# A change to a kernel

A Trainium2 kernel in Tile. Each change is traced through the code before it is run; then its result is given, and at the end why.

## The inputs

From the reference program:

~~~python
D_MODEL = 1024
BATCH = 1
SEQ = 512
DEPTH = 2
GRID_W = 64
CTX_LEN = 256
D_CONV = 512
CONV_K = 31
D_SSD = 512
SSD_HEADDIM = 64
SSD_HEADS = D_SSD // SSD_HEADDIM
SSD_GROUPS = 2
SSD_STATE = 128
SSD_CONV_K = 5
SSD_CHUNK = 128
D_BC = SSD_GROUPS * SSD_STATE
D_XBC = D_SSD + 2 * D_BC
D_MIX = D_CONV + D_SSD
D_IN = 2 * D_CONV + D_SSD + D_XBC + 2 * SSD_HEADS
MOE_GROUPS = 4
MOE_PER_GROUP = 4
N_EXPERTS = MOE_GROUPS * MOE_PER_GROUP
MOE_TOPK = 2
EXPERT_FF = 256
RMS_EPS = 1e-6
LN_EPS = 1e-5
kernel_name = "hymba_conformer_ssd_hmoe_prefix_dit"
_drawn_inputs = setup_inputs
def setup_inputs(seed: int = 0) -> dict:
    key = jax.random.key(seed)
    ks = iter(jax.random.split(key, 40))
    f32 = jnp.float32
    def nrm(shape, scale):
        return scale * jax.random.normal(next(ks), shape, f32)
    def gain(shape):
        return 1.0 + nrm(shape, 0.02)
    dt0 = jnp.exp(jax.random.uniform(next(ks), (DEPTH, 2, SSD_HEADS), f32,
                                     math.log(1e-3), math.log(1e-1)))
    return {
        "x": nrm((BATCH, SEQ, D_MODEL), 1.0),
        "c": nrm((BATCH, D_MODEL), 1.0),
        "ctx": nrm((BATCH, CTX_LEN, D_MODEL), 1.0),
        "c_ctx": nrm((D_MODEL,), 1.0),
        "w_ada": nrm((DEPTH, D_MODEL, 6 * D_MODEL), 0.5 * D_MODEL ** -0.5),
        "b_ada": nrm((DEPTH, 6 * D_MODEL), 0.02),
        "g_mix": gain((DEPTH, D_MODEL)),
        "g_ffn": gain((DEPTH, D_MODEL)),
        "w_in": nrm((DEPTH, D_MODEL, D_IN), D_MODEL ** -0.5),
        "conv_w": nrm((DEPTH, CONV_K, D_CONV), CONV_K ** -0.5),
        "conv_b": nrm((DEPTH, D_CONV), 0.02),
        "conv_ln_g": gain((DEPTH, D_CONV)),
        "conv_ln_b": nrm((DEPTH, D_CONV), 0.02),
        "ssd_conv_w": nrm((DEPTH, SSD_CONV_K, D_XBC), SSD_CONV_K ** -0.5),
        "ssd_conv_b": nrm((DEPTH, D_XBC), 0.02),
        "dt_bias": dt0 + jnp.log(-jnp.expm1(-dt0)),
        "a_log": jnp.log(jax.random.uniform(next(ks), (DEPTH, 2, SSD_HEADS), f32, 1.0, 16.0)),
        "d_skip": gain((DEPTH, SSD_HEADS)),
        "ssd_norm_g": gain((DEPTH, D_SSD)),
        "w_out": nrm((DEPTH, D_MIX, D_MODEL), D_MIX ** -0.5),
        "w_router_group": nrm((DEPTH, D_MODEL, MOE_GROUPS), D_MODEL ** -0.5),
        "b_router_group": nrm((DEPTH, MOE_GROUPS), 0.01),
        "w_router_expert": nrm((DEPTH, D_MODEL, N_EXPERTS), D_MODEL ** -0.5),
        "b_router_expert": nrm((DEPTH, N_EXPERTS), 0.01),
        "w_gate": nrm((DEPTH, N_EXPERTS, D_MODEL, EXPERT_FF), D_MODEL ** -0.5),
        "w_up": nrm((DEPTH, N_EXPERTS, D_MODEL, EXPERT_FF), D_MODEL ** -0.5),
        "w_down": nrm((DEPTH, N_EXPERTS, EXPERT_FF, D_MODEL), EXPERT_FF ** -0.5),
        "g_final": gain((D_MODEL,)),
    }
def setup_inputs(seed=0):
    import zlib
    import numpy as np
    out = dict(_drawn_inputs(seed))
    spreads = {}
    factors = {'ctx': 3.786,
     'c_ctx': 3.158,
     'g_mix': 3.989,
     'g_ffn': 3.431,
     'conv_b': 4.487,
     'conv_ln_g': 7.657,
     'conv_ln_b': 6.524,
     'ssd_conv_b': 4.738,
     'd_skip': 64.0,
     'ssd_norm_g': 6.37,
     'b_router_group': 8.0,
     'b_router_expert': 8.0,
     'g_final': 9.855}
    for name, (base, spread) in spreads.items():
        noise = np.random.default_rng([zlib.crc32(name.encode()), seed]).standard_normal(out[name].shape)
        drawn = base * np.exp(spread * noise) if base else spread * noise
        out[name] = jnp.asarray(drawn.astype(out[name].dtype))
    for name, factor in factors.items():
        out[name] = (out[name] * factor).astype(out[name].dtype)
    return out
~~~

## The kernel

This version passes the check below. Parts that the changes do not touch are left out, as marked.

~~~python
from contextlib import ExitStack
import concourse.bass as bass
import concourse.tile as tile
from concourse import mybir
from concourse.bass import ds
from concourse._compat import with_exitstack
F32 = mybir.dt.float32
F32R = mybir.dt.float32r
BF = mybir.dt.bfloat16
I32 = mybir.dt.int32
AF = mybir.ActivationFunctionType
OP = mybir.AluOpType
# ... lines 13 to 15 left out
P = 128
D = 1024
NL, NX = 512, 256
NT = NL + NX
K8 = 8
NE = 16
NH = 8
# ... lines 23 to 26 left out
def bcast(src, offset, ap):
    return bass.AP(tensor=src.tensor, offset=src.offset + offset, ap=ap)
@with_exitstack
def hybrid_kernel(ctx: ExitStack, tc: tile.TileContext, x, c, ctxt, c_ctx, w_ada, b_ada, g_mix, g_ffn,
                  w_in, conv_w, conv_b, conv_ln_g, conv_ln_b, ssd_conv_w, ssd_conv_b, dt_bias, a_log,
                  d_skip, ssd_norm_g, w_out, w_rg, b_rg, w_re, b_re, w_gate, w_up, w_down, g_final,
                  out, dbg=None, stop=None):
    nc = tc.nc
    dbg = dbg or (lambda *a: None)
    V, G, S, T = nc.vector, nc.gpsimd, nc.scalar, nc.tensor
    const = ctx.enter_context(tc.tile_pool(name="const", bufs=1))
    main = ctx.enter_context(tc.tile_pool(name="main", bufs=1))
    sml = ctx.enter_context(tc.tile_pool(name="sml", bufs=2))
    psum = ctx.enter_context(tc.tile_pool(name="psum", bufs=2, space=PSUM))
    dram = ctx.enter_context(tc.tile_pool(name="dram", bufs=1, space=DRAM))
    def mm_tile():
        return psum.tile([P, 1024], F32, name="mm")
    def tp_tile():
# ... lines 45 to 54 stand in the diff
    crow = startp.tile([16, P], F32, name="crow")
    nc.sync.dma_start(out=crow[0:8, :], in_=c[0].rearrange("(k p) -> k p", p=P))
    nc.sync.dma_start(out=crow[8:16, :], in_=c_ctx.rearrange("(k p) -> k p", p=P))
    X = load_x()
    ones = const.tile([P, P], F32, name="ones")
    V.memset(ones, 1.0)
    inv512 = const.tile([P, P], F32, name="inv512")
    V.memset(inv512, 1.0 / 512.0)
    def tri(name, pat, cm, op, dt=F32):
        t = const.tile([P, P], dt, name=name)
        G.affine_select(out=t, in_=ones, pattern=[[pat, P]], compare_op=op, fill=0.0, base=0,
                        channel_multiplier=cm)
        return t
    ident = tri("ident", 1, -1, OP.is_equal)
# ... lines 69 to 77 left out
    G.affine_select(out=sel8, in_=ones[:, 0:8].rearrange("p (j s) -> p j s", s=2),
# ... lines 79 to 82 left out
    G.affine_select(out=tmp4, in_=ones[:, 0:80].rearrange("p (j s) -> p j s", s=20),
                    pattern=[[-32, 4], [-1, 20]], compare_op=OP.is_equal, fill=0.0, base=0,
                    channel_multiplier=1)
    V.tensor_reduce(selsum, tmp4.rearrange("p j s -> p s j"), axis=AX.X, op=OP.add)
    iota128 = const.tile([P, P], F32, name="iota128")
    G.iota(iota128, pattern=[[1, P]], base=0, channel_multiplier=0, allow_small_or_imprecise_dtypes=True)
    tokid = const.tile([P, 6], F32, name="tokid")
    G.iota(tokid, pattern=[[P, 6]], base=0, channel_multiplier=1, allow_small_or_imprecise_dtypes=True)
    base16 = const.tile([P, 16], F32, name="base16")
    G.iota(base16, pattern=[[P, 16]], base=0, channel_multiplier=0, allow_small_or_imprecise_dtypes=True)
# ... lines 93 to 96 left out
    def columns(rows, n, name, pool=const):
        ps = sm_tile()
        T.transpose(ps[:, :n], rows, ident[:n, :n])
# ... lines 100 to 104 left out
    S.activation(csil, ccol, AF.Silu)
    cstat = const.tile([P, K8, 16, 2], F32, name="cstat")
    V.tensor_copy(cstat, csil.rearrange("p (s k) -> p k s", s=2)[:, :, None, :].to_broadcast([P, K8, 16, 2]))
# ... lines 108 to 110 left out
    dsk = const.tile([P, 2, 8], F32, name="dsk")
    rb = const.tile([P, 2, 20], F32, name="rb")
    wr = const.tile([P, 2, K8, 32], F32, name="wr")
# ... lines 114 to 116 left out
    def params():
        prow = main.tile([120, P], F32, name="t4", bufs=8)
        for off, n, src in ((0, 8, conv_b), (8, 8, conv_ln_g), (16, 8, conv_ln_b), (24, 16, ssd_conv_b)):
            nc.sync.dma_start(out=prow[off:off + n, :], in_=src.rearrange("l (k p) -> (l k) p", p=P))
        nc.sync.dma_start(out=prow[40:120, :], in_=ssd_conv_w.rearrange("l t (k p) -> (l t k) p", p=P))
        cwrow = main.tile([124, 2, P], F32, name="t4", bufs=8)
# ... lines 123 to 125 left out
        nc.sync.dma_start(out=dsk.rearrange("p l e -> p (l e)"), in_=bcast(d_skip, 0, [[0, P], [1, 16]]))
# ... lines 127 to 133 left out
        for rows, dst in ((prow, pcol), (cwrow[:, 0], cwcol[0]), (cwrow[:, 1], cwcol[1])):
            n = dst.shape[1]
            ps = sm_tile()
            T.transpose(ps[:, :n], rows, ident[:n, :n])
            V.tensor_copy(dst, ps[:, :n])
        S.activation(av, alog, AF.Exp)
        V.tensor_scalar(av, av, -1.0, None, op0=OP.mult)
    adad = {}
    adaT = {}
    def ada_steps(l, t):
        bt = main.tile([P, 512], F32, name="ad", bufs=3)
        nc.sync.dma_start(out=bt, in_=bcast(b_ada, l * 6144 + t * 2048, [[512, 4], [0, 32], [1, 512]]))
        gm = None
        if t != 1:
            gm = main.tile([P, 512], F32, name="ad", bufs=3)
            lo = 64 if t == 0 else 0
            V.memset(gm[64 - lo:128 - lo, :], 1.0)
            src = g_mix if t == 0 else g_ffn
            nc.sync.dma_start(out=gm[lo:lo + 64, :], in_=bcast(src, l * D, [[512, 2], [0, 32], [1, 512]]))
            V.tensor_scalar(bt[lo:lo + 64, :], bt[lo:lo + 64, :], 1.0, None, op0=OP.add)
        ps = sm_tile()
        for k in range(K8):
            w = main.tile([P, 2048], F32, name="wraw", bufs=3)
            nc.sync.dma_start(out=w, in_=w_ada[l, k * P:(k + 1) * P, t * 2048:(t + 1) * 2048])
            for j in range(4):
                T.matmul(ps[32 * j:32 * j + 32, :], cstat[:, k].rearrange("p r s -> p (r s)"),
                         w[:, j * 512:(j + 1) * 512], start=(k == 0), stop=(k == K8 - 1))
            if k < K8 - 1:
# ... lines 162 to 164 left out
        if gm is not None:
            V.tensor_mul(sb, sb, gm)
        if t == 0:
            ps = sm_tile()
            for cc in range(4):
                T.matmul(ps[:, cc * 8:cc * 8 + 8], sb[:, cc * P:(cc + 1) * P],
# ... lines 171 to 174 left out
        else:
            ad = dram.tile([P, 512], F32, name=f"ada{l}{t}")
            nc.scalar.dma_start(out=ad, in_=sb)
            adad[l, t] = ad
        yield
    queue = []
    def ada_fill(n):
        while n and queue:
            if next(queue[0], "end") == "end":
                queue.pop(0)
            else:
                n -= 1
    def shift1(l, k, s):
# ... lines 188 to 199 stand in the diff
        r = sml.tile([P, 8], F32, name="rstd")
        G.tensor_tensor(r[:, :n], ms[:, :n], mhalf[:, :n], op=OP.pow)
        return r
# ... lines 203 to 209 stand in the diff
        t = main.tile([P, 512], F32, name="t4", bufs=8)
        if mode == 0:
            V.tensor_scalar(t[:, :n], src, scale, bias, op0=OP.mult, op1=OP.add)
        else:
# ... lines 214 to 227 stand in the diff
            raw = st.enter_context(tc.tile_pool(name="rawp", bufs=1)).tile([P, K8, NT], F32, name="raw")
            for c0, c1, t0, t1, s in streams:
# ... lines 230 to 236 stand in the diff
            begin()
            params()
        else:
            begin()
        q = quarters()
        hh, hl = q[0:2], q[2:4]
        for c0, c1, t0, t1, s in streams if l else ((0, 0, 0, NT, 0),):
            for k in range(K8):
                for d0, d1, s in ((t0, t1, s),) if l else ((0, NL, 0), (NL, NT, 1)):
                    n = d1 - d0
# ... lines 247 to 253 stand in the diff
                        mode = 2 if s else 0
                    modulate(src, n, hh[k // 4][:, k % 4, d0:d1], hl[k // 4][:, k % 4, d0:d1],
                             gain1(l, k, s), shift1(l, k, s), mode)
        if raw is not None:
            st.close()
        return (lambda k, a, b: hh[k // 4][:, k % 4, a:b]), (lambda k, a, b: hl[k // 4][:, k % 4, a:b])
    def load_w(src, c0, n, extra=None):
        kper = 8 if n == P else 4
        w = n + (0 if extra is None else 16)
        ts = []
        for k0 in range(0, K8, kper):
            t = main.tile([P, kper, w], F32, name="wp", bufs=2)
            r = src[k0 * P:(k0 + kper) * P]
            nc.sync.dma_start(out=t[:, :, :n], in_=r[:, c0:c0 + n].rearrange("(k p) n -> p k n", p=P))
            if extra is not None:
                nc.sync.dma_start(out=t[:, :, n:w],
                                  in_=r[:, extra:extra + 16].rearrange("(k p) n -> p k n", p=P))
            ts.append(t)
        return ts
    def split_w(raw, eng):
        parts = []
        kper = K8 // len(raw)
        for t in raw:
            hi = main.tile([P, kper, t.shape[2]], F32R, name="t4", bufs=8)
            lo = main.tile([P, kper, t.shape[2]], F32R, name="t4", bufs=8)
            S.copy(hi, t)
            eng.tensor_sub(lo, t, hi)
            parts.append((hi, lo))
        return [(lambda k, a, b, q=q: parts[k // kper][q][:, k % kper, a:b]) for q in range(2)]
    def weights(reqs, eng):
        raw = [load_w(*reqs[0])]
        nxt = None
        for i in range(len(reqs)):
            cur = nxt if nxt is not None else split_w(raw.pop(0), eng)
            nxt = None
            if i + 1 < len(reqs):
                raw.append(load_w(*reqs[i + 1]))
                nxt = split_w(raw.pop(0), eng)
            yield cur
    def mm3(dst, k, lh, ll, rh, rl):
        T.matmul(dst, lh, rh, start=(k == 0), stop=False)
        T.matmul(dst, lh, rl, start=False, stop=False)
        T.matmul(dst, ll, rh, start=False, stop=(k == K8 - 1))
    for l in range(2):
        last = l == 1
# ... lines 299 to 306 left out
        stream = weights(reqs, G)
        first = []
        hh, hl = norm_in(l, X, lambda: first.append(next(stream)))
        if l == 0:
            queue.extend(ada_steps(*lt) for lt in ((0, 1), (0, 2), (1, 0)))
        else:
            queue.append(ada_steps(1, 2))
# ... lines 314 to 316 left out
        mixp = mix_stack.enter_context(tc.tile_pool(name=f"mix{l}", bufs=1))
        xz = main.tile([P, 2, 6, 512], F32, name="bigA")
        xs, zs = xz[:, 0], xz[:, 1]
        BT = mixp.tile([P, 2, NT], F32, name="BT")
        CT = mixp.tile([P, 2, NT], F32, name="CT")
        def vtile():
            t = mixp.tile([P, 4, NT], F32, name="v")
            return [t[:, i] for i in range(4)]
        vt = vtile()
        def proj_T(wh, wl, full):
            ps = mm_tile()
            for k in range(K8):
                for t0, t1 in ((0, NL), (NL, NT))[:2 if full else 1]:
                    mm3(ps[:, t0:t1], k, wh(k, 0, P), wl(k, 0, P),
                        hh(k, t0, t1), hl(k, t0, t1))
            return ps
        ng = NL if last else NT
        for i in range(4):
            wh, wl = first.pop() if first else next(stream)
            ps = proj_T(wh, wl, not last)
            S.activation(vt[i][:, :ng], ps[:, :ng], AF.Sigmoid)
            ada_fill(1)
            wh, wl = next(stream)
            ps = proj_T(wh, wl, not last)
            V.tensor_mul(vt[i][:, :ng], ps[:, :ng], vt[i][:, :ng])
            ada_fill(2)
        dtr = mixp.tile([P, 2, 6, 8], F32, name="dtr")
        def z_chunk(half, i, wh, wl):
            n = 272 if half == 0 else 256
            only_dt = last and i >= 4
# ... lines 347 to 350 left out
            for k in range(K8):
                mm3(ps[:, a:n], k, hh(k, i * P, (i + 1) * P), hl(k, i * P, (i + 1) * P),
                    wh(k, a, n), wl(k, a, n))
# ... lines 354 to 358 left out
        wh, wl = next(stream)
# ... lines 360 to 369 left out
        V.tensor_tensor(den, den, f96(dtr), op=OP.min)
        S.activation(u, den, AF.Exp)
        V.tensor_scalar(den, u, 2.0, None, op0=OP.add)
# ... lines 373 to 382 left out
        V.scalar_tensor_tensor(f96(dts), f96(dtr), 0.0, hn, op0=OP.max, op1=OP.add)
        V.tensor_mul(dA, dts, av[:, l].rearrange("p (d h) -> p d h", d=2)[:, :, None, :].to_broadcast([P, 2, 6, 8]))
        ps = sm_tile()
# ... lines 386 to 389 left out
        ex = mixp.tile([P, 3, 2, 6, 8], F32, name="ex")
        S.activation(ex.rearrange("p q d c h -> p (q d c h)"), ps[:, :288], AF.Exp)
        V.tensor_mul(ex[:, 1], ex[:, 1], dts)
        def t2_tile():
            return mixp.tile([P, 512], F32, name="t2", bufs=5)
        def hbc(t, d, c, n):
            return t[:, d, c, :, None].to_broadcast([P, NH, n])
        def hview(t):
            return t.rearrange("p (h q) -> p h q", h=NH)
        def xbc_tile(ct):
            wh, wl = next(stream)
            full = not (last and ct >= 6)
            ps = proj_T(wh, wl, full)
            xpt = main.tile([P, 776], F32, name="t4", bufs=8)
# ... lines 404 to 410 left out
            xa = main.tile([P, 772], F32, name="t4", bufs=8)
# ... lines 412 to 420 left out
            for t0, t1, a0 in segs:
                if ct < 4:
                    dst = xa[:, a0:a0 + t1 - t0]
                elif ct < 6:
                    dst = BT[:, ct - 4, t0:t1]
                else:
                    dst = CT[:, ct - 6, t0:t1]
                S.activation(dst, xa[:, a0:a0 + t1 - t0], AF.Silu, bias=bcol)
                if ct < 4:
                    pt = tp_tile()
                    nch = (t1 - t0) // P
                    for q in range(nch):
                        T.transpose(pt[:, q * P:(q + 1) * P], dst[:, q * P:(q + 1) * P], ident)
                    c0 = t0 // P
                    S.copy(xs[:, c0:c0 + nch, ct * P:(ct + 1) * P],
# ... lines 436 to 439 left out
        def rest():
# ... lines 441 to 443 left out
            wh, wl = next(stream)
            for i in range(6):
                z_chunk(1, i, wh, wl)
# ... lines 447 to 450 left out
        def fill(n):
            for _ in range(n):
                next(left, None)
        def tapc(k, ct):
            return cwcol[l][:, k * 4 + ct:k * 4 + ct + 1]
        acc = mixp.tile([P, 4, NT], F32, name="acc")
        def conv_lat(ct, eng):
            src, dst = vt[ct], acc[:, ct]
            eng.tensor_scalar(dst[:, :NL], src[:, :NL], tapc(15, ct), None, op0=OP.mult)
            s3 = src[:, :NL].rearrange("p (r w) -> p r w", w=64)
            d3 = dst[:, :NL].rearrange("p (r w) -> p r w", w=64)
            for k in range(31):
# ... lines 463 to 468 left out
                else:
# ... lines 470 to 472 left out
                    da, sa = dst[:, b0 * 64:b1 * 64], src[:, (b0 + o) * 64:(b1 + o) * 64]
                eng.scalar_tensor_tensor(da, sa, tapc(k, ct), da, op0=OP.mult, op1=OP.add)
        def conv_ctx(ct, eng):
            src, dst = vt[ct], acc[:, ct]
            eng.tensor_scalar(dst[:, NL:NT], src[:, NL:NT], tapc(15, ct), None, op0=OP.mult)
            for k in range(31):
# ... lines 479 to 481 left out
                a0, a1 = NL + max(0, -o), NT - max(0, o)
                eng.scalar_tensor_tensor(dst[:, a0:a1], src[:, a0 + o:a1 + o], tapc(k, ct), dst[:, a0:a1],
                                         op0=OP.mult, op1=OP.add)
        for ct in range(4):
            conv_lat(ct, V)
            if not last:
                conv_ctx(ct, V)
        def ln_steps():
            for ct in range(4):
                V.tensor_scalar(acc[:, ct, :ng], acc[:, ct, :ng], pcol[:, 4 * l + ct:4 * l + ct + 1], None, op0=OP.add)
            sq = vtile()[0]
            G.tensor_add(sq[:, :ng], acc[:, 0, :ng], acc[:, 1, :ng])
            G.tensor_add(sq[:, :ng], sq[:, :ng], acc[:, 2, :ng])
            G.tensor_add(sq[:, :ng], sq[:, :ng], acc[:, 3, :ng])
            yield
            pm = mm_tile()
            for t0, t1 in ((0, NL), (NL, NT))[:1 if last else 2]:
                T.matmul(pm[:, t0:t1], inv512, sq[:, t0:t1], start=True, stop=True)
            V.tensor_tensor(acc[:, :, :ng], acc[:, :, :ng], pm[:, None, :ng].to_broadcast([P, 4, ng]), op=OP.subtract)
            sq2 = vtile()
            for ct in range(4):
                S.activation(sq2[ct][:, :ng], acc[:, ct, :ng], AF.Square)
            for ct in (1, 2, 3):
                G.tensor_add(sq2[0][:, :ng], sq2[0][:, :ng], sq2[ct][:, :ng])
            yield
            n = ng // P
            ps = sm_tile()
            for i in range(n):
                T.matmul(ps[:, i:i + 1], sq2[0][:, i * P:(i + 1) * P], ones[:, 0:1], start=True, stop=True)
            r = rstd_of(ps, n, 512.0, LN_EPS)
            yield
            pr = mm_tile()
            for i in range(n):
                T.matmul(pr[:, i * P:(i + 1) * P], r[:, i:i + 1].to_broadcast([P, P]), ident, start=True, stop=True)
            V.tensor_mul(acc[:, :, :ng], acc[:, :, :ng], pr[:, None, :ng].to_broadcast([P, 4, ng]))
            for ct in range(4):
                S.activation(acc[:, ct, :ng], acc[:, ct, :ng], AF.Silu, scale=pcol[:, 8 + 4 * l + ct:9 + 4 * l + ct],
                             bias=pcol[:, 16 + 4 * l + ct:17 + 4 * l + ct])
            yield
        ln = ln_steps()
# ... lines 522 to 531 stand in the diff
            xw = main.tile([P, 2, 512], F32, name="t4", bufs=8)
            G.tensor_mul(v4(xw), hview(xs[:, c, :])[:, None].to_broadcast([P, 2, NH, 64]), both(ex[:, 1], c, 64))
            pt = tp_tile()
            for g in range(2):
                T.transpose(pt[:, g * P:(g + 1) * P], BT[:, g, c * P:(c + 1) * P], ident)
            Bt = t2_tile()
# ... lines 538 to 550 stand in the diff
                ln_fill()
        chain = ((4, 5, 0, 1, 2), (5, 4, 3, 2, 1))
        for i in range(1, 5):
# ... lines 554 to 566 stand in the diff
                            compare_op=OP.is_ge, fill=0.0, base=0, channel_multiplier=1)
            ps = mm_tile()
            for h in range(2):
# ... lines 570 to 579 stand in the diff
                            compare_op=OP.is_ge, fill=0.0, base=0, channel_multiplier=1)
            V.tensor_add(Kf, Kf, Kb)
# ... lines 582 to 600 stand in the diff
                         start=True, stop=True)
            V.tensor_mul(E.rearrange("p (g h) q -> p g h q", g=2), E.rearrange("p (g h) q -> p g h q", g=2),
                         pq[:, :256].rearrange("p (g q) -> p g q", g=2)[:, :, None, :].to_broadcast([P, 2, 4, P]))
# ... lines 604 to 610 stand in the diff
            ss = sml.tile([P, 8], F32, name="ss")
            S.activation(junk, Y, AF.Square, accum_out=ss[:, 0:1])
            r = rstd_of(ss, 1, 512.0, RMS_EPS)
            V.scalar_tensor_tensor(Y, Y, r[:, 0:1], sng, op0=OP.mult, op1=OP.mult)
            pt = tp_tile()
            for f in range(4):
                T.transpose(pt[:, f * P:(f + 1) * P], Y[:, f * P:(f + 1) * P], ident)
# ... lines 618 to 644 stand in the diff
        ntok = nchk * P
        E_x, M_x = EXTRA[l], MAXOV[l]
        nblk = NE + M_x
        nst = (NE + E_x) * P
# ... lines 649 to 690 stand in the diff
                    for k in range(4):
                        T.transpose(pt[:, k * P:(k + 1) * P], h2[:, (4 * h + k) * P:(4 * h + k + 1) * P], ident)
                    S.copy(h2q[h][:, :, i * P:(i + 1) * P], pt.rearrange("p (k t) -> p k t", k=4))
        pl = mm_tile()
        for kk in range(2):
            for t0, t1 in ((0, NL), (NL, NT))[:1 if last else 2]:
                for j in range(4):
                    T.matmul(pl[32 * j:32 * j + 32, t0:t1], wr[:, l, kk * 4 + j, :], h2q[kk][:, j, t0:t1],
                             start=(kk == 0), stop=(kk == 1))
        lp = main.tile([P, NT], F32, name="t4", bufs=8)
        V.tensor_copy(lp[:, :ntok], pl[:, :ntok])
        pg = sm_tile()
        for i in range(nchk):
            T.matmul(pg[:, i * 20:(i + 1) * 20], lp[:, i * P:(i + 1) * P], selsum, start=True, stop=True)
# ... lines 705 to 708 left out
        V.tensor_add(lg, pg[:, :C * 20].rearrange("p (c e) -> p c e", c=C), rb[:, l, None, :].to_broadcast([P, C, 20]))
        L4, L16 = lg[:, :, 0:4], lg[:, :, 4:20]
        def bc4(t, n=4):
            return t[:, :, None].to_broadcast([P, C, n])
# ... lines 713 to 722 left out
        V.tensor_reduce(gmax, L4, axis=AX.X, op=OP.max)
        ge = rt("ge", C, 4)
        V.tensor_sub(ge, L4, bc4(gmax))
        S.activation(ge, ge, AF.Exp)
        gprob = rt("gprob", C)
        V.tensor_reduce(gprob, ge, axis=AX.X, op=OP.add)
# ... lines 729 to 731 left out
        V.tensor_mul(el16, L16.rearrange("p c (g e) -> p c g e", g=4), ohg[:, :, :, None].to_broadcast([P, C, 4, 4]))
        el = rt("el", C, 4)
        V.tensor_reduce(el, el16.rearrange("p c g e -> p c e g"), axis=AX.X, op=OP.add)
        emax = rt("emax", C)
        V.tensor_reduce(emax, el, axis=AX.X, op=OP.max)
        V.tensor_sub(el, el, bc4(emax))
        S.activation(el, el, AF.Exp)
        v1 = rt("v1", C)
        V.tensor_reduce(v1, el, axis=AX.X, op=OP.max)
        oh1 = first_onehot(el, v1, "oh1")
        el2 = rt("el2", C, 4)
        V.scalar_tensor_tensor(el2, oh1, -2.0, el, op0=OP.mult, op1=OP.add)
        v2 = rt("v2", C)
        V.tensor_reduce(v2, el2, axis=AX.X, op=OP.max)
# ... lines 746 to 754 left out
        for q, o in enumerate((oh1, oh2)):
            V.tensor_mul(OH[:, q].rearrange("p c (g e) -> p c g e", g=4), ohg[:, :, :, None].to_broadcast([P, C, 4, 4]),
                         o[:, :, None, :].to_broadcast([P, C, 4, 4]))
        OHs = rt("OHs", C, 16, dt=BF)
        V.tensor_add(OHs, OH[:, 0], OH[:, 1])
        pk = sm_tile()
        T.matmul(pk[:, :C * 16], LTb, OHs.rearrange("p c e -> p (c e)"), start=True, stop=True)
        T.matmul(pk[:, 256:256 + C * 16], onesb, OHs.rearrange("p c e -> p (c e)"), start=True, stop=True)
# ... lines 763 to 771 left out
        V.tensor_scalar(nov, cnt, 128.0, None, op0=OP.is_gt)
# ... lines 773 to 775 left out
        src = nov
        for d, dst in ((1, pa), (2, pb), (4, pa), (8, pb)):
            V.tensor_copy(dst[:, :d], src[:, :d])
            V.tensor_add(dst[:, d:], src[:, d:], src[:, :16 - d])
            src = dst
        ninc = src
        Dv = rt("Dv", 16)
        V.tensor_sub(Dv, ninc, nov)
        V.tensor_scalar(Dv, Dv, 128.0, 128.0 * (NE - 1), op0=OP.mult, op1=OP.add)
        V.tensor_sub(Dv, Dv, base16)
        SL = rt("SL", C, 16)
        V.scalar_tensor_tensor(SL, R, 128.0, Dv[:, None, :].to_broadcast([P, C, 16]), op0=OP.is_ge, op1=OP.mult)
        V.tensor_add(SL, SL, R)
        V.tensor_add(SL, SL, base16[:, None, :].to_broadcast([P, C, 16]))
        V.tensor_mul(OH, OH, SL[:, None].to_broadcast([P, 2, C, 16]))
        slot = rt("slot", 2, C)
        V.tensor_reduce(slot, OH, axis=AX.X, op=OP.add)
# ... lines 793 to 795 left out
        V.tensor_scalar(slotc, slot, float(nst), None, op0=OP.min)
        bi, ri = rt("bi", 2, C, dt=I32), rt("ri", 2, C, dt=I32)
        V.tensor_scalar(bi, sloti, 7, None, op0=OP.arith_shift_right)
        V.tensor_scalar(ri, sloti, 127, None, op0=OP.bitwise_and)
# ... lines 800 to 802 left out
        RK = [main.tile([P, C, P], F32, name="t4", bufs=8) for q in range(2)]
# ... lines 804 to 847 left out
        def load_expert(e, kind):
# ... lines 849 to 851 left out
                ts = [main.tile([P, 3072], F32, name="Hq", bufs=4) for _ in range(2)]
            else:
                ts = [main.tile([P, 2048], F32, name="wraw", bufs=3) for _ in range(3)]
            srcs = [w[l][e] if isinstance(e, int) else w[l][ds(e, 1)].rearrange("a r f -> (a r) f")
                    for w in (w_gate, w_up, w_down)]
            srcs = [sr.rearrange("(p k) f -> p k f", p=P) for sr in srcs]
            W = []
            for j, (sr, nk) in enumerate(zip(srcs, (8, 8, 2))):
                f = 2048 // nk
                parts = []
                if kind == 1:
                    h = nk // 2
                    for q in range(2):
                        v = ts[q][:, j * 1024:(j + 1) * 1024].rearrange("p (k f) -> p k f", k=h)
                        nc.sync.dma_start(out=v, in_=sr[:, q * h:(q + 1) * h, :])
                        parts += [v[:, k, :] for k in range(h)]
                else:
                    t = ts[0][:, j * 2048:(j + 1) * 2048] if kind == 0 else ts[j]
                    v = t.rearrange("p (k f) -> p k f", k=nk)
                    nc.sync.dma_start(out=v, in_=sr)
                    parts = [v[:, k, :] for k in range(nk)]
                W.append(parts)
            return W
        def gather(icol):
            xg = main.tile([P, D], F32, name="t4", bufs=8)
            G.indirect_dma_start(out=xg, out_offset=None, in_=h2d,
                                 in_offset=bass.IndirectOffsetOnAxis(ap=icol, axis=0))
            return xg
        def turn(xg):
            xT = main.tile([P, K8, P], F32, name="t4", bufs=8)
            xg3 = xg.rearrange("t (p k) -> t k p", k=K8)
            for h in range(2):
                pt = tp_tile()
                for k in range(4):
                    T.transpose(pt[:, k * P:(k + 1) * P], xg3[:, 4 * h + k, :], ident)
                (S.copy if h else V.tensor_copy)(xT[:, 4 * h:4 * h + 4, :], pt.rearrange("p (k t) -> p k t", k=4))
            return xT
        def up(w, xT, wcol):
            ph = sm_tile()
            for q in range(2):
                for k in range(K8):
                    T.matmul(ph[:, q * 256:(q + 1) * 256], xT[:, k, :], w[q][k], start=(k == 0), stop=(k == K8 - 1))
            hid = main.tile([P, 512], F32, name="ad", bufs=3)
            S.activation(hid[:, 0:256], ph[:, 0:256], AF.Silu)
            V.scalar_tensor_tensor(hid[:, 0:256], hid[:, 0:256], wcol, ph[:, 256:512], op0=OP.mult, op1=OP.mult)
            return hid
        def turn_hid(hid):
            pt = sm_tile()
            h3 = hid[:, 0:256].rearrange("t (p k) -> t k p", k=2)
            for k in range(2):
                T.transpose(pt[:, k * P:(k + 1) * P], h3[:, k, :], ident)
            V.tensor_copy(hid[:, 256:512], pt[:, 0:256])
            return hid[:, 256:512].rearrange("p (k t) -> p k t", k=2)
        def down(w, hT, dst):
            py = mm_tile()
            for h in range(2):
                for k in range(2):
                    T.matmul(py[:, h * 512:(h + 1) * 512], hT[:, k, :], w[2][k][:, h * 512:(h + 1) * 512],
                             start=(k == 0), stop=(k == 1))
            y = main.tile([P, D], F32, name="t4", bufs=8)
            V.tensor_copy(y[:, 0:512], py[:, 0:512])
            S.copy(y[:, 512:1024], py[:, 512:1024])
            if dst is not None:
# ... lines 915 to 917 left out
        ws, hids = {}, {}
        def fetch(b):
# ... lines 920 to 923 left out
            ws[b] = load_expert(e, (0, 1, 1, 2)[b % 4])
            return gather(idx[:, b:b + 1])
        xT = turn(fetch(0))
        for b in range(nb):
            xg = fetch(b + 1) if b + 1 < nb else None
            hids[b] = up(ws[b], xT, cw[:, b:b + 1])
            hT = turn_hid(hids[b - 1]) if b else None
            if xg is not None:
                xT = turn(xg)
            if b:
                down(ws[b - 1], hT, ysl[(b - 1) * P:b * P, :])
        down(ws[nb - 1], turn_hid(hids[nb - 1]), ysl[(nb - 1) * P:nb * P, :])
        nrun = nc.values_load(ebi[0:1, M_x:M_x + 1], min_val=E_x, max_val=M_x)
        grow = row_bcast(l, *[(2, 1, st[4]) for st in act_streams])
        with tc.For_i(E_x, nrun) as i:
# ... lines 939 to 945 left out
            w = load_expert(e, 0)
            y = down(w, turn_hid(up(w, turn(gather(ic[:, 0:1])), wc[:, 0:1])), None)
            icf = moep.tile([P, 1], F32, name="icf")
            V.tensor_copy(icf, ic)
            for c0, c1, t0, t1, s in act_streams:
                for j in range(c0, c1):
                    pick = moep.tile([P, P], F32, name="pick")
                    V.tensor_scalar(pick, iota128, icf[:, 0:1], float(-j * P), op0=OP.subtract, op1=OP.is_equal)
                    py = mm_tile()
# ... lines 955 to 962 stand in the diff
        for c0, c1, t0, t1, s in act_streams:
            for i in range(c0, c1):
                ya = main.tile([P, D], F32, name="t4", bufs=8)
                yb = main.tile([P, D], F32, name="t4", bufs=8)
                for q, t in enumerate((ya, yb)):
# ... lines 968 to 993 stand in the diff
        "w_out", "w_router_group", "b_router_group", "w_router_expert", "b_router_expert",
        "w_gate", "w_up", "w_down", "g_final"]
_OUTS = [((1, 512, 1024), "float32")]
def kernel(**inputs):
    import numpy as _np
    import concourse.bacc as _bacc
    import concourse.tile as _tile
    from concourse import mybir as _mybir
# ... lines 1002 to 1004 left out
    for name in _INS:
        a = _np.ascontiguousarray(inputs[name])
        arrays[f"in_{name}_dram"] = a
        args.append(nc.dram_tensor(f"in_{name}_dram", a.shape, _mybir.dt.from_np(a.dtype), kind="ExternalInput").ap())
    for i, (shape, dtype) in enumerate(_OUTS):
        dt = _mybir.dt.from_np(_np.dtype(dtype))
        args.append(nc.dram_tensor(f"out_{i}_dram", shape, dt, kind="ExternalOutput").ap())
# ... lines 1012 to 1014 left out
    got = tuple(r.results[0][f"out_{i}_dram"] for i in range(len(_OUTS)))
    return got[0]
~~~

## The check

Each version is built for the chip and then run in the instruction-level simulator with its race detector on. The run must end, and the outputs must be finite and agree with the reference within bounds. A version can fail by a data race, a semaphore race, a deadlock, NaN or inf, wrong values, a read of memory that it has not written, or a refusal by the build. The simulator fills memory that was never written with NaN and refuses most reads of bytes that still belong to an earlier tile. Tile gives a tile its slot at its first write; tiles of one tag take their slots in the order in which the code first writes them, while other ready work may be reordered; a deadlock over slots is found when the kernel is built.

## Change 1, to the kernel above

~~~diff
--- before.py
+++ after.py
@@ -45,10 +45,16 @@
         return psum.tile([P, 512], F32, name="tp")
     def sm_tile():
         return psum.tile([P, 512], F32, name="sm")
+    def chunk(src, i):
+        return src[i * P:(i + 1) * P, :].rearrange("p (s f) -> p s f", s=2)
+    def halves(t):
+        return t.rearrange("p (s f) -> p s f", s=2)
     def load_x():
-        t = main.tile([P, 6, D], F32, name="bigA")
-        nc.sync.dma_start(out=t[:, 0:4, :], in_=x[0].rearrange("(c p) d -> p c d", p=P))
-        nc.sync.dma_start(out=t[:, 4:6, :], in_=ctxt[0].rearrange("(c p) d -> p c d", p=P))
+        t = main.tile([P, 2, 6, 512], F32, name="bigA")
+        for src, c0, c1 in ((x, 0, 4), (ctxt, 4, 6)):
+            for h in range(2):
+                nc.sync.dma_start(out=t[:, h, c0:c1, :],
+                                  in_=src[0].rearrange("(c p) (s f) -> s p c f", p=P, s=2)[h])
         return t
     start_stack = ExitStack()
     startp = start_stack.enter_context(tc.tile_pool(name="startp", bufs=1))
@@ -188,12 +194,12 @@
         return adaT[l][:, k % 4, k // 4, s:s + 1]
     def gain1(l, k, s):
         return adaT[l][:, k % 4, 2 + k // 4, s:s + 1]
-    def row_bcast(l, *which):
-        r = main.tile([P, 2, 2, 512], F32, name="wraw", bufs=3)
+    def row_bcast(l, *which, tile=None):
+        r = main.tile([P, 2, 2, 512], F32, name="wraw", bufs=3) if tile is None else tile
         for i, (t, jj, s) in enumerate(which):
             nc.sync.dma_start(out=r[:, i], in_=bcast(adad[l, t], (64 * jj + s) * 512,
                                                      [[0, P], [32 * 512, 2], [1, 512]]))
-        return [r[:, i].rearrange("p h f -> p (h f)") for i in range(len(which))]
+        return [r[:, i] for i in range(len(which))]
     def rstd_of(ss, n, width, eps):
         ms = sml.tile([P, 8], F32, name="ms")
         V.tensor_scalar(ms[:, :n], ss[:, :n], 1.0 / width, eps, op0=OP.mult, op1=OP.add)
@@ -203,7 +209,7 @@
     streams = ((0, 4, 0, NL, 0), (4, 6, NL, NT, 1))
     def sumsq(src, ss, i):
         junk = main.tile([P, D], F32, name="t4", bufs=8)
-        S.activation(junk, src, AF.Square, accum_out=ss[:, i:i + 1])
+        S.activation(halves(junk), src, AF.Square, accum_out=ss[:, i:i + 1])
     def quarters():
         return [main.tile([P, 4, NT], F32R, name="Hq", bufs=4) for _ in range(4)]
     def modulate(src, n, hi, lo, scale, bias, mode):
@@ -214,14 +220,16 @@
             S.activation(t[:, :n], src, AF.Identity, scale=scale, bias=bias)
         S.copy(hi, t[:, :n])
         (G if mode == 2 else V).tensor_sub(lo, t[:, :n], hi)
+    def xcol(X, i, k):
+        return X[:, k // 4, i, (k % 4) * P:(k % 4 + 1) * P]
     def norm_in(l, X, begin):
         ss = sml.tile([P, 8], F32, name="ss")
         for c0, c1, t0, t1, s in streams:
             for i in range(c0, c1):
-                sumsq(X[:, i, :], ss, i)
+                sumsq(X[:, :, i, :], ss, i)
             r = rstd_of(ss[:, c0:c1], c1 - c0, D, RMS_EPS)
             for i in range(c0, c1):
-                V.tensor_scalar(X[:, i, :], X[:, i, :], r[:, i - c0:i - c0 + 1], None, op0=OP.mult)
+                V.tensor_scalar(X[:, :, i, :], X[:, :, i, :], r[:, i - c0:i - c0 + 1], None, op0=OP.mult)
         raw = None
         if l == 0:
             st = ExitStack()
@@ -230,7 +238,7 @@
                 for k in range(K8):
                     ps = tp_tile()
                     for i in range(c0, c1):
-                        T.transpose(ps[:, (i - c0) * P:(i - c0 + 1) * P], X[:, i, k * P:(k + 1) * P], ident)
+                        T.transpose(ps[:, (i - c0) * P:(i - c0 + 1) * P], xcol(X, i, k), ident)
                     (S.copy if k % 2 else V.tensor_copy)(raw[:, k, t0:t1], ps[:, :t1 - t0])
             for _ in ada_steps(0, 0):
                 pass
@@ -247,7 +255,7 @@
                     if raw is None:
                         src = tp_tile()[:, :n]
                         for i in range(c0, c1):
-                            T.transpose(src[:, (i - c0) * P:(i - c0 + 1) * P], X[:, i, k * P:(k + 1) * P], ident)
+                            T.transpose(src[:, (i - c0) * P:(i - c0 + 1) * P], xcol(X, i, k), ident)
                         mode = k % 2
                     else:
                         src = raw[:, k, d0:d1]
@@ -522,10 +530,11 @@
         ln_fill = lambda: next(ln, None)
         sng = main.tile([P, 512], F32, name="ad", bufs=3)
         nc.sync.dma_start(out=sng, in_=bcast(ssd_norm_g, l * 512, [[0, P], [1, 512]]))
-        St = {}
-        for cs in ((4, 5), (0, 3), (1, 2)):
-            t = main.tile([P, 2, 2, 512], F32, name="wraw", bufs=3)
-            St.update({c: t[:, i] for i, c in enumerate(cs)})
+        Sa, Sb, Sc = [main.tile([P, 4, 512], F32, name="wraw", bufs=3) for _ in range(3)]
+        St = {4: [Sa[:, 0], Sa[:, 1]], 5: [Sa[:, 2], Sa[:, 3]], 1: [Sb[:, 0], Sb[:, 1]],
+              2: [Sb[:, 2], Sb[:, 3]], 0: [Sc[:, 0], None], 3: [None, Sc[:, 1]]}
+        dskI = Sc[:, 2:4].rearrange("p a (h q) -> p (a h) q", q=P)
+        V.tensor_mul(dskI, ident[:, None, :].to_broadcast([P, NH, P]), dsk[:, l, :, None].to_broadcast([P, NH, P]))
         v4 = lambda t: t.rearrange("p d (h q) -> p d h q", h=NH)
         both = lambda t, c, n: t[:, :, c, :, None].to_broadcast([P, 2, NH, n])
         for c in (4, 5, 0, 3, 1, 2):
@@ -538,13 +547,14 @@
             V.tensor_copy(Bt[:, :256], pt[:, :256])
             ps = mm_tile()
             for d in range(2):
-                if (d, c) in ((0, 3), (1, 0)):
+                if St[c][d] is None:
                     continue
                 for g in range(2):
                     T.matmul(ps[:, d * 512 + g * 256:d * 512 + (g + 1) * 256], Bt[:, g * P:(g + 1) * P],
                              xw[:, d, g * 256:(g + 1) * 256], start=True, stop=True)
-            d0, d1 = (1, 2) if c == 3 else (0, 1) if c == 0 else (0, 2)
-            S.copy(St[c][:, d0:d1].rearrange("p d f -> p (d f)"), ps[:, d0 * 512:d1 * 512])
+            for d in range(2):
+                if St[c][d] is not None:
+                    S.copy(St[c][d], ps[:, d * 512:(d + 1) * 512])
             if c != 4:
                 fill(1)
             if c in (5, 3, 2):
@@ -554,13 +564,10 @@
             for d in range(2):
                 c0, c1 = chain[d][i - 1], chain[d][i]
                 t = t2_tile()
-                V.tensor_mul(hview(t), hview(St[c0][:, d]), hbc(ex[:, 2], d, c1, 64))
-                V.tensor_add(St[c1][:, d], St[c1][:, d], t)
+                V.tensor_mul(hview(t), hview(St[c0][d]), hbc(ex[:, 2], d, c1, 64))
+                (G if d else V).tensor_add(St[c1][d], St[c1][d], t)
         prev = ({5: 4, 0: 5, 1: 0, 2: 1, 3: 2}, {4: 5, 3: 4, 2: 3, 1: 2, 0: 1})
-        def prep(i):
-            c = order[i]
-            Vf = main.tile([P, NH, P], F32, name="t4", bufs=8)
-            Vb = main.tile([P, NH, P], F32, name="t4", bufs=8)
+        def prep(c):
             G.affine_select(out=Vf, in_=hbc(dA, 0, c, P), pattern=[[0, NH], [1, P]],
                             compare_op=OP.is_ge, fill=0.0, base=0, channel_multiplier=-1)
             G.affine_select(out=Vb, in_=hbc(dA, 1, c, P), pattern=[[0, NH], [-1, P]],
@@ -570,10 +577,8 @@
                 d = ps[:, h * 512:(h + 1) * 512].rearrange("p (h q) -> p h q", q=P)
                 T.matmul(d, GT, Vf[:, 4 * h:4 * h + 4, :], start=True, stop=False)
                 T.matmul(d, LT, Vb[:, 4 * h:4 * h + 4, :], start=False, stop=True)
-            E = Er[:, i % 3]
+            E = main.tile([P, NH, P], F32, name="t4", bufs=8)
             S.activation(E.rearrange("p h q -> p (h q)"), ps, AF.Exp)
-            Kf = main.tile([P, NH, P], F32, name="t4", bufs=8)
-            Kb = main.tile([P, NH, P], F32, name="t4", bufs=8)
             G.affine_select(out=Kf, in_=hbc(dts, 0, c, P), pattern=[[0, NH], [1, P]],
                             compare_op=OP.is_ge, fill=0.0, base=0, channel_multiplier=-1)
             G.affine_select(out=Kb, in_=hbc(dts, 1, c, P), pattern=[[0, NH], [-1, P]],
@@ -582,19 +587,19 @@
             V.tensor_mul(E, E, Kf)
             return E
         def fin(c, E):
-            Y = t2_tile()
-            G.tensor_mul(hview(Y), hview(xs[:, c, :]), dsk[:, l, :, None].to_broadcast([P, NH, 64]))
             dirs = [d for d in range(2) if c in prev[d]]
             pf = mm_tile()
             for d in dirs:
-                H = St[prev[d][c]][:, d]
+                H = St[prev[d][c]][d]
                 for g in range(2):
                     T.matmul(pf[:, d * 512 + g * 256:d * 512 + (g + 1) * 256], CT[:, g, c * P:(c + 1) * P],
                              H[:, g * 256:(g + 1) * 256], start=True, stop=True)
+            Y = t2_tile()
             for i, d in enumerate(dirs):
-                t = t2_tile()
+                t = t2_tile() if i else Y
                 V.tensor_mul(hview(t), hview(pf[:, d * 512:(d + 1) * 512]), hbc(ex[:, 0], d, c, 64))
-                (V if i else G).tensor_add(Y, Y, t)
+                if i:
+                    G.tensor_add(Y, Y, t)
             pq = sm_tile()
             for g in range(2):
                 T.matmul(pq[:, g * P:(g + 1) * P], BT[:, g, c * P:(c + 1) * P], CT[:, g, c * P:(c + 1) * P],
@@ -604,7 +609,9 @@
             py = sm_tile()
             for h in range(NH):
                 T.matmul(py[:, h * 64:(h + 1) * 64], E[:, h, :], xs[:, c, h * 64:(h + 1) * 64],
-                         start=True, stop=True)
+                         start=True, stop=False)
+                T.matmul(py[:, h * 64:(h + 1) * 64], dskI[:, h, :], xs[:, c, h * 64:(h + 1) * 64],
+                         start=False, stop=True)
             V.tensor_add(Y, Y, py)
             V.tensor_mul(Y, Y, zs[:, c, :])
             junk = t2_tile()
@@ -618,27 +625,61 @@
             p3 = pt.rearrange("p (f t) -> p f t", f=4)
             S.copy(mss[0][:, :, c * P:(c + 1) * P], p3)
             V.tensor_sub(mss[1][:, :, c * P:(c + 1) * P], p3, mss[0][:, :, c * P:(c + 1) * P])
-        mss = [main.tile([P, 4, NT], F32R, name="Hq", bufs=4) for _ in range(2)]
-        order = (1, 2, 0, 3) if last else (4, 5, 1, 2, 0, 3)
         fill(99)
-        ln_fill()
-        Er = mixp.tile([P, 3, NH, P], F32, name="v")
-        Es = [prep(i) for i in range(2)]
-        for i, c in enumerate(order):
-            if i + 2 < len(order):
-                Es.append(prep(i + 2))
-            fin(c, Es[i])
         for _ in ln:
             pass
+        mss = [main.tile([P, 4, NT], F32R, name="Hq", bufs=4) for _ in range(2)]
         mcv = [main.tile([P, 4, NT], F32R, name="Hq", bufs=4) for _ in range(2)]
+        mh = lambda k, a, b: (mcv, mss)[k // 4][0][:, k % 4, a:b]
+        ml = lambda k, a, b: (mcv, mss)[k // 4][1][:, k % 4, a:b]
+        act_streams = streams[:1 if last else 2]
+        load_wo = lambda n4: load_w(w_out[l], 256 * n4, 256)
+        def residual(i):
+            src = (chunk(xsave, i) if last else chunk(x[0], i)) if i < 4 else chunk(ctxt[0], i - 4)
+            nc.sync.dma_start(out=X1[:, :, i, :], in_=src)
+        def out_proj(n4, w, i0):
+            wh, wl = w
+            cs = slice(256 * (n4 % 2), 256 * (n4 % 2) + 256)
+            ps = sm_tile()
+            for i in range(i0, i0 + 2):
+                d = ps[:, (i - i0) * 256:(i - i0 + 1) * 256]
+                for k in range(K8):
+                    mm3(d, k, mh(k, i * P, (i + 1) * P), ml(k, i * P, (i + 1) * P), wh(k, 0, 256), wl(k, 0, 256))
+            t = main.tile([P, 2, 256], F32, name="ad", bufs=3)
+            V.tensor_mul(t, ps.rearrange("p (c f) -> p c f", c=2),
+                         rows[i0 // 4][:, n4 // 2, None, cs].to_broadcast([P, 2, 256]))
+            xc = X1[:, n4 // 2, i0:i0 + 2, cs]
+            V.tensor_add(xc, xc, t)
+        X1 = xz
+        order = tuple(range(ng // P))
+        ahead = 3
+        K3 = mixp.tile([P, 3, NH, P], F32, name="v")
+        Vf, Vb, Kf = K3[:, 0], K3[:, 1], K3[:, 2]
         for ct in range(4):
             S.copy(mcv[0][:, ct, :ng], acc[:, ct, :ng])
             (V if ct % 2 else G).tensor_sub(mcv[1][:, ct, :ng], acc[:, ct, :ng], mcv[0][:, ct, :ng])
-        mh = lambda k, a, b: (mcv, mss)[k // 4][0][:, k % 4, a:b]
-        ml = lambda k, a, b: (mcv, mss)[k // 4][1][:, k % 4, a:b]
+        acc2 = mixp.tile([P, 3, 2, 512], F32, name="acc")
+        Kb = acc2[:, 0].rearrange("p a (h q) -> p (a h) q", q=P)
+        rows = row_bcast(l, *[(1, 0, st[4]) for st in act_streams], tile=acc2[:, 1:3])
+        Es = [prep(c) for c in order[:ahead]]
+        ws = {}
+        for c in order:
+            fin(c, Es[c])
+            residual(c)
+            if c + ahead < len(order):
+                Es.append(prep(c + ahead))
+            if c == 1:
+                ws[0] = split_w(load_wo(0), V)
+            if c == order[-1]:
+                ws[1] = split_w(load_wo(1), G)
+            if c % 2:
+                out_proj(0, ws[0], c - 1)
+        for n4 in range(1, 4):
+            if n4 < 3:
+                ws[n4 + 1] = split_w(load_wo(n4 + 1), G)
+            for i0 in order[::2]:
+                out_proj(n4, ws[n4], i0)
         mix_stack.close()
-        if stop == f"mix{l}":
-            return
         moe_stack = ExitStack()
         moep = moe_stack.enter_context(tc.tile_pool(name=f"moe{l}", bufs=1))
         nchk = 4 if last else 6
@@ -649,42 +690,16 @@
         h2d = dram.tile([ntok, D], F32, name=f"h2d{l}")
         ysl = dram.tile([nst + 1, D], F32, name=f"ysl{l}")
         nc.sync.dma_start(out=ysl[nst:nst + 1, :].rearrange("o (p k) -> (o p) k", p=P), in_=zrow)
-        X1 = main.tile([P, 6, D], F32, name="bigA")
-        if not last:
-            nc.sync.dma_start(out=X1[:, 0:4, :], in_=x[0].rearrange("(c p) d -> p c d", p=P))
-            nc.sync.dma_start(out=X1[:, 4:6, :], in_=ctxt[0].rearrange("(c p) d -> p c d", p=P))
-        else:
-            nc.sync.dma_start(out=X1[:, 0:4, :], in_=xsave)
-        act_streams = streams[:1 if last else 2]
-        rows = row_bcast(l, *[(1, 0, st[4]) for st in act_streams])
-        stream = weights([(w_out[l], 256 * n4, 256) for n4 in range(4)], G)
-        for n4 in range(4):
-            wh, wl = next(stream)
-            cs = slice(256 * n4, 256 * n4 + 256)
-            for c0, c1, t0, t1, s in act_streams:
-                for i0 in range(c0, c1, 2):
-                    ps = sm_tile()
-                    for i in range(i0, i0 + 2):
-                        d = ps[:, (i - i0) * 256:(i - i0 + 1) * 256]
-                        for k in range(K8):
-                            mm3(d, k, mh(k, i * P, (i + 1) * P), ml(k, i * P, (i + 1) * P), wh(k, 0, 256), wl(k, 0, 256))
-                    t = main.tile([P, 2, 256], F32, name="ad", bufs=3)
-                    V.tensor_mul(t, ps.rearrange("p (c f) -> p c f", c=2),
-                                 rows[s][:, None, cs].to_broadcast([P, 2, 256]))
-                    V.tensor_add(X1[:, i0:i0 + 2, cs], X1[:, i0:i0 + 2, cs], t)
-        dbg(f"x1_{l}", X1[:, :ng // P], F32)
-        if stop == f"wout{l}":
-            return
         h2q = [main.tile([P, 4, NT], F32, name="Hq", bufs=4) for _ in range(2)]
         for c0, c1, t0, t1, s in act_streams:
             gr, sr = row_bcast(l, (2, 0, s), (1, 1, s))
             for i in range(c0, c1):
                 ss = sml.tile([P, 8], F32, name="ss")
-                sumsq(X1[:, i, :], ss, 0)
+                sumsq(X1[:, :, i, :], ss, 0)
                 r = rstd_of(ss, 1, D, RMS_EPS)
                 h2 = main.tile([P, D], F32, name="t4", bufs=8)
-                V.scalar_tensor_tensor(h2, X1[:, i, :], r[:, 0:1], gr, op0=OP.mult, op1=OP.mult)
-                V.tensor_add(h2, h2, sr)
+                V.scalar_tensor_tensor(halves(h2), X1[:, :, i, :], r[:, 0:1], gr, op0=OP.mult, op1=OP.mult)
+                V.tensor_add(halves(h2), halves(h2), sr)
                 nc.scalar.dma_start(out=h2d[i * P:(i + 1) * P, :], in_=h2)
                 for h in range(2):
                     pt = tp_tile()
@@ -955,8 +970,8 @@
                     for h in range(2):
                         T.matmul(py[:, h * 512:(h + 1) * 512], pick, y[:, h * 512:(h + 1) * 512], start=True, stop=True)
                     t = main.tile([P, D], F32, name="t4", bufs=8)
-                    V.tensor_mul(t, py, grow[s])
-                    V.tensor_add(X1[:, j, :], X1[:, j, :], t)
+                    V.tensor_mul(halves(t), halves(py), grow[s])
+                    V.tensor_add(X1[:, :, j, :], X1[:, :, j, :], halves(t))
         if not last:
             for _ in ada_steps(1, 1):
                 pass
@@ -968,26 +983,25 @@
                     G.indirect_dma_start(out=t, out_offset=None, in_=ysl,
                                          in_offset=bass.IndirectOffsetOnAxis(ap=slotc[:, q, i:i + 1], axis=0))
                 V.tensor_add(ya, ya, yb)
-                V.tensor_mul(ya, ya, grow[s])
-                V.tensor_add(X1[:, i, :], X1[:, i, :], ya)
-        dbg(f"x2_{l}", X1[:, :ng // P], F32)
+                V.tensor_mul(halves(ya), halves(ya), grow[s])
+                V.tensor_add(X1[:, :, i, :], X1[:, :, i, :], halves(ya))
         moe_stack.close()
         if stop == f"moe{l}":
             return
         X = X1
         if not last:
             xsave = dram.tile([NL, D], F32, name="xsave")
-            xsave = xsave.rearrange("(c p) d -> p c d", p=P)
-            nc.scalar.dma_start(out=xsave, in_=X[:, 0:4, :])
+            for i in range(4):
+                nc.scalar.dma_start(out=chunk(xsave, i), in_=X[:, :, i, :])
     gf = main.tile([P, D], F32, name="t4", bufs=8)
     nc.sync.dma_start(out=gf, in_=bcast(g_final, 0, [[0, P], [1, D]]))
     ss = sml.tile([P, 8], F32, name="ss")
     for i in range(4):
-        sumsq(X[:, i, :], ss, i)
+        sumsq(X[:, :, i, :], ss, i)
     r = rstd_of(ss, 4, D, RMS_EPS)
     for i in range(4):
         o = main.tile([P, D], F32, name="t4", bufs=8)
-        V.scalar_tensor_tensor(o, X[:, i, :], r[:, i:i + 1], gf, op0=OP.mult, op1=OP.mult)
+        V.scalar_tensor_tensor(halves(o), X[:, :, i, :], r[:, i:i + 1], halves(gf), op0=OP.mult, op1=OP.mult)
         nc.sync.dma_start(out=out[0, i * P:(i + 1) * P, :], in_=o)
 _INS = ["x", "c", "ctx", "c_ctx", "w_ada", "b_ada", "g_mix", "g_ffn", "w_in", "conv_w", "conv_b",
         "conv_ln_g", "conv_ln_b", "ssd_conv_w", "ssd_conv_b", "dt_bias", "a_log", "d_skip", "ssd_norm_g",
~~~

### Trace

1. The hunks, in order.
- `chunk`, `halves` and `load_x`: `bigA` becomes `[P, 2, 6, 512]`.
- `row_bcast`: optional `tile`; it returns `[P, 2, 512]`.
- `sumsq`, `xcol`, `norm_in`: the same new indexing, 3-D operands.
- `St`: three `wraw` tiles `Sa`, `Sb`, `Sc`; `dskI` sits in `Sc[:, 2:4]`.
- State copies go per direction; half of the chain adds go to GpSimd.
- `prep`: `Vf`, `Vb`, `Kf` in `K3` (tag `v`), `Kb` in `acc2` (tag `acc`), `E` in `t4`.
- `fin`: the skip term becomes a second matmul into `py`.
- Output projection moves into the mixer: `X1 = xz`, `rows` in `acc2[:, 1:3]`, `ws` in `t4`.
- MoE, `xsave` and the final norm follow the layout; the old `X1` block goes.

2. Layout. In `load_x`, `rearrange("(c p) (s f) -> s p c f")[h]` gives `[P, c, 512]`, equal to `t[:, h, c0:c1, :]`. `xcol` takes half `k // 4`, columns `(k % 4) * P`; k = 0 gives 0, k = 3 gives 384 of half 0, k = 7 gives 384 of half 1, which is column 896. `chunk(src, i)` gives `[P, 2, 512]`, matching `X1[:, :, i, :]`. At l = 1, X is the previous `xz`, allocated `[P, 2, 6, 512]`. The layouts agree everywhere printed.

3. Does `accum_out` with a `[P, 2, 512]` input still give one sum? The Trainium skill's ScalarE tables page says that the accumulator adds the results along the free dim. Source and output carry the same three dimensions and the target is `[P, 1]` per instruction, so 1024 values go into one sum. Nothing printed splits it by dimension; a small residual doubt remains.

4. States. `(0,3)` and `(1,0)` were skipped before; now `St[3][0]` and `St[0][1]` are None, the same pairs. Chain 0 is 4, 5, 0, 1, 2, reading `[0]` of each: all present. Chain 1 is 5, 4, 3, 2, 1, reading `[1]`: `St[3][1] = Sc[:, 1]`, present. `prev` uses 4, 5, 0, 1, 2 for d = 0 and 5, 4, 3, 2, 1 for d = 1, so no None is reached, and each was filled by `S.copy(St[c][d], ...)`. GpSimd adds operands in SBUF only: `St` and `t`. Legal.

5. `wraw` slots. `Sc` is first written by the `dskI` multiply, `Sa` at c = 4, `Sb` at c = 1. Could `fill` starve on `wraw` through `ada_steps`? Before c = 1 two are held and one is free; from c = 1 all three are held, as in the old layout. The body of `rest` is partly left out, but the number free never reaches zero earlier than it did. `Sa`, `Sb`, `Sc` hold 2048 floats each, the tag's size. Next new user is `gr, sr` after the mixer, when `fin` has ended.

6. `dskI`. `Sc[:, 2:4]` as `p (a h) q` is `[P, 8, 128]` with uniform step 128. It holds `ident * dsk[h]`, so `dskI.T @ xs` is the skip term. `dsk` is loaded in `params()` during `norm_in(0)`, before this read. `E` and `xs` are F32 too, so precision is not cut to F32R.

7. `py` accumulation. For h = 0: E matmul with start sets columns 0..63, then the `dskI` matmul with `start=False` adds. h = 1 starts and clears the bank's bits, but group 0 is finished. h = 7 ends at column 512. Could the h+1 start overtake the h add? The PSUM page of the Trainium skill says that two groups open at once in one bank and quadrant spoil each other if both start. Both matmuls of h follow one another in code, the second depends only on the first and on `dskI` and `xs`, long ready; `E` readiness is common to all h. TensorE completes matmuls in program order, so the groups stay closed in turn.

8. `fin` without the old `Y` product. c = 4 has `dirs` [1], c = 5 has [0], 0..3 have both. i = 0 always exists and writes `Y` as `t`; i = 1 adds on GpSimd from SBUF. So `Y` is written before `V.tensor_add(Y, Y, py)`.

9. `K3` and `acc2`. Tag `v`: 4·768·4 = 12288 B; `K3` is 3·8·128·4 = 12288 B. Its earlier holders are `vt`, `sq`, `sq2`; `for _ in ln: pass` exhausts them before `prep`. Tag `acc`: 12288 B, and `acc2` is 3·2·512·4 = 12288 B. Last reads of `acc` are the `S.copy` and `tensor_sub` into `mcv`, coded before the first write to `acc2` by the `rows` DMA. No cycle. Repeated `prep` rewrites `Vf` after earlier matmuls read it: tile history orders that. `prep` finds `Vf`, `Kb` as closure names, bound before the first call.

10. `t4`, 8 slots. Start: E0, E1, E2. c = 0: `fin(0)` frees E0, E3 is made. c = 1: E1 freed, E4 made, then `ws[0]` takes 4: live E2, E3, E4 plus 4 = 7. c = 2: E2 freed, E5: still 7. c = 3 and 4: no prep. c = 5: all E freed, `ws[1]` takes 4: total 8; `fin` takes none. Then `out_proj(0, ws[0], 4)` frees four before `ws[2]` at n4 = 1; `ws[3]` at n4 = 2 follows the last use of `ws[1]`. Last layer: E2, E3 plus 4 at c = 1. Never above 8.

11. Other tags. `Hq`: `fill(99)` ends reads of `hh`, `hl`; `mss` and `mcv` take four, `h2q` comes after the last `out_proj`. `ad`: `sng` plus `t` leaves two for `t`, provided no suspended `ada_steps` holds `bt` and `gm`. Lines that pump the queue are left out; no printed line after this point drains `(0,2)`, whose result `adad[0,2]` is read soon after, which suggests an empty queue. `wp`: two tiles, consumed at once by `split_w`.

12. Overwriting `xz`. `residual(c)` writes both halves of chunk c after `fin(c)` read `xs[:, c]` and `zs[:, c]`. Does any later instruction read old chunk c? `prep` reads only `dA` and `dts`; later `fin` calls read their own chunk; the `xw` products are earlier. The DMA waits for those readers through tile history.

13. `out_proj`. At c = 1, `i0 = 0`: `mss` chunks 0, 1 and residuals 0, 1 exist, `ws[0]` was just made. n4 = 3: half 1, columns 256..511, weight columns 768..1023: matches. `rows[i0 // 4][:, n4 // 2, None, cs]` is `[P, 1, 256]`; i0 = 4 takes row 1, present when not last. `adad[0,1]`: roughly eight yields against twelve `ada_fill` steps printed; `adad[1,1]` comes from `ada_steps(1, 1)`. Written in time.

14. MoE and end. `grow[s]`, `gr`, `sr` are `[P, 2, 512]`, used with `halves`. `xsave` is no longer rearranged, and `chunk(xsave, i)` addresses the same rows on write and read. Final `halves(gf)` agrees.

15. Forecast: no fault follows. The riskiest new access is the residual DMA over `xs`/`zs`, closed by `fin(c, Es[c])` standing before `residual(c)`. Remaining doubt lies in slot use in left-out lines and in the builder's view of 3-D `accum_out`.

Verdict before the run: it passes the check (chance of passing: 82 in 100).

### Result

The version passed the check.

## Why change 1 passed

A near version deadlocked:

~~~text
DeadlockException: Deadlock detected!
Tile wraw_3885 (needed by I-3888, InstDMACopy from kernel.py::882) is waiting for a slot of tag 'wraw' (without tag= or offset=, a tile's tag is its name) of pool 'main' (bufs=3); all of that tag's slots are held by wraw_1933, wraw_3439, wraw_3534.
Tile t4_2691 (needed by I-2692, InstActivation from kernel.py::581) is waiting for a slot of tag 't4' (without tag= or offset=, a tile's tag is its name) of pool 'main' (bufs=8); all of that tag's slots are held by t4_2563, t4_2564, t4_2567, t4_2568, t4_2575, t4_2576, t4_2579, t4_2580.
[cut]
~~~

From that version to this one:

~~~diff
--- before.py
+++ after.py
@@ -634,5 +634,5 @@
         ml = lambda k, a, b: (mcv, mss)[k // 4][1][:, k % 4, a:b]
         act_streams = streams[:1 if last else 2]
-        stream = weights([(w_out[l], 256 * n4, 256) for n4 in range(4)], G)
+        load_wo = lambda n4: load_w(w_out[l], 256 * n4, 256)
         def residual(i):
             src = (chunk(xsave, i) if last else chunk(x[0], i)) if i < 4 else chunk(ctxt[0], i - 4)
@@ -663,5 +663,5 @@
         rows = row_bcast(l, *[(1, 0, st[4]) for st in act_streams], tile=acc2[:, 1:3])
         Es = [prep(c) for c in order[:ahead]]
-        w = None
+        ws = {}
         for c in order:
             fin(c, Es[c])
@@ -669,11 +669,15 @@
             if c + ahead < len(order):
                 Es.append(prep(c + ahead))
+            if c == 1:
+                ws[0] = split_w(load_wo(0), V)
+            if c == order[-1]:
+                ws[1] = split_w(load_wo(1), G)
             if c % 2:
-                w = w or next(stream)
-                out_proj(0, w, c - 1)
+                out_proj(0, ws[0], c - 1)
         for n4 in range(1, 4):
-            w = next(stream)
+            if n4 < 3:
+                ws[n4 + 1] = split_w(load_wo(n4 + 1), G)
             for i0 in order[::2]:
-                out_proj(n4, w, i0)
+                out_proj(n4, ws[n4], i0)
         mix_stack.close()
         moe_stack = ExitStack()
~~~

The tightest place is tag `t4`, `bufs=8`, in the first layer (`ahead = 3`, six chunks). In the passing version E2, E3, E4 are live when `ws[0] = split_w(load_wo(0), V)` at c = 1 takes four slots: 7. `fin(2)` frees one before E5 takes one: 7. `ws[1]` is written under `if c == order[-1]:` after the last `fin`: 4 + 4 = 8. `ws[2]` then reuses the slots of `ws[0]`.

The near version used `weights(...)`, whose first `next` splits request 0 and, before `yield cur`, also request 1: eight `t4` tiles at c = 1. Five fit beside E2 to E4; `fin(2)` to `fin(4)` free the other three slots. E5, written by `S.activation(... AF.Exp)` in `prep(5)`, comes next in code order and finds none. The weights of request 0 stay until `out_proj(0, w, 4)`, which needs `fin(5)`, which needs E5: a cycle.

The message agrees: `t4_2691`, needed by an InstActivation, waits for a slot while eight `t4` tiles hold the tag; that these are the two splits is likely, since it names no variables. The stuck `wraw_3885` is likely downstream. The rule, slots taken in order of first write, is Tile's, as the check states it; the message names only the waiting tiles and the holders. The near version gave no program.

On a chip. No chip run of this version is shown, and a pass in the simulator leaves that open.

The trace in hindsight. Step 10 decided it: its `t4` counts, 7 after c = 1, 7 at c = 2 and 8 at c = 5, recount correctly, as do the 12288 B sums of step 9. Step 15 put the riskiest access at the residual DMA, though the tightest margin was step 10's.

The pass settles step 3's doubt on a `[P, 2, 512]` input with `accum_out`, in the simulator only. Steps 5, 11 and 13 rested on left-out lines (`rest`, the queue pump, the yields in `ada_steps`). Step 7 took code order as issue order for two ready matmuls.

To carry over. When weight loads move into a loop that shares a slot tag with per-chunk tiles, count that tag's live tiles in code order at each iteration, including what a prefetching generator splits before it yields.
